# A change to a kernel

A Trainium2 kernel in raw Bass. Each change is traced through the code before it is run; then its result is given, and at the end why.

## The inputs

From the reference program:

~~~python
D_MODEL = 2048
BATCH = 1
SEQ = 256
DEPTH = 2
GRID_W = 64
CTX_LEN = 256
N_MIXERS = 2
N_HEADS = 16
N_KV_HEADS = 4
HEAD_DIM = D_MODEL // N_HEADS
KV_GROUP = N_HEADS // N_KV_HEADS
KV_DIM = N_KV_HEADS * HEAD_DIM
QKV_DIM = D_MODEL + 2 * KV_DIM
ROPE_THETA = 10000.0
Q_BLOCK = 128
N_FOURIER_GROUPS = 8
FOURIER_GROUP_DIM = D_MODEL // N_FOURIER_GROUPS
D_FF = 4 * D_MODEL
N_MOD = 6
EPS = 1e-6
N_ATTN_LAYERS = (DEPTH + N_MIXERS - 1) // N_MIXERS
N_FOURIER_LAYERS = DEPTH // N_MIXERS
kernel_name = "hybrid_gqa_fourier_dit_block"
_drawn_inputs = setup_inputs
def setup_inputs(seed: int = 0) -> dict:
    key = jax.random.key(seed)
    ks = jax.random.split(key, 16)
    f32 = jnp.float32
    def normal(k, shape, std):
        return jax.random.normal(k, shape, f32) * std
    return {
        "x": normal(ks[0], (BATCH, SEQ, D_MODEL), 1.0),
        "c": normal(ks[1], (BATCH, D_MODEL), 1.0),
        "ctx": normal(ks[2], (BATCH, CTX_LEN, D_MODEL), 1.0),
        "c_ctx": normal(ks[3], (D_MODEL,), 1.0),
        "ada_w": normal(ks[4], (DEPTH, D_MODEL, N_MOD * D_MODEL), 0.02),
        "ada_b": normal(ks[5], (DEPTH, N_MOD * D_MODEL), 0.05),
        "norm_mix_g": 1.0 + normal(ks[6], (DEPTH, D_MODEL), 0.02),
        "norm_mlp_g": 1.0 + normal(ks[7], (DEPTH, D_MODEL), 0.02),
        "attn_w_qkv": normal(ks[8], (N_ATTN_LAYERS, D_MODEL, QKV_DIM), D_MODEL ** -0.5),
        "attn_q_norm_g": 1.0 + normal(ks[9], (N_ATTN_LAYERS, HEAD_DIM), 0.02),
        "attn_k_norm_g": 1.0 + normal(ks[10], (N_ATTN_LAYERS, HEAD_DIM), 0.02),
        "attn_w_o": normal(ks[11], (N_ATTN_LAYERS, D_MODEL, D_MODEL), D_MODEL ** -0.5),
        "fourier_w_o": normal(ks[12], (N_FOURIER_LAYERS, D_MODEL, D_MODEL), D_MODEL ** -0.5),
        "mlp_w1": normal(ks[13], (DEPTH, D_MODEL, D_FF), D_MODEL ** -0.5),
        "mlp_w2": normal(ks[14], (DEPTH, D_FF, D_MODEL), D_FF ** -0.5),
        "final_norm_g": 1.0 + normal(ks[15], (D_MODEL,), 0.02),
    }
def setup_inputs(seed=0):
    import zlib
    import numpy as np
    out = dict(_drawn_inputs(seed))
    spreads = {}
    factors = {'norm_mix_g': 8.0,
     'norm_mlp_g': 2.786,
     'attn_q_norm_g': 8.0,
     'attn_k_norm_g': 8.0,
     'final_norm_g': 2.774}
    for name, (base, spread) in spreads.items():
        noise = np.random.default_rng([zlib.crc32(name.encode()), seed]).standard_normal(out[name].shape)
        drawn = base * np.exp(spread * noise) if base else spread * noise
        out[name] = __import__('jax').numpy.asarray(drawn.astype(out[name].dtype))
    for name, factor in factors.items():
        out[name] = (out[name] * factor).astype(out[name].dtype)
    return out
~~~

## The kernel

This version passes the check below. Parts that the changes do not touch are left out, as marked.

~~~python
from contextlib import ExitStack
import numpy as np
import concourse.bass as bass
from concourse import mybir
F32 = mybir.dt.float32
F32R = mybir.dt.float32r
ALU = mybir.AluOpType
ACT = mybir.ActivationFunctionType
AX_X = mybir.AxisListType.X
P = 128
D = 2048
KT = D // P
# ... lines 13 to 16 left out
GRID_W = 64
EPS = 1e-6
ROOT_D = float(D) ** 0.5
ROOT_HD = float(HD) ** 0.5
SCALE = float(HD) ** -0.5
NC = 1024
RAW = 3
SPLIT = 4
LOOKAHEAD = 4
QKV = 48
P_WO = (24, 168)
P_UP = (40, 184)
P_DOWN = (104, 248)
SUMS = [(0, 2), (0, 3), (0, 4), (1, 0), (0, 5), (1, 1), (1, 2), (1, 4), (1, 3), (1, 5)]
ROWS = {6: 0}
GATES = {0: 0, 4: 1, 9: 2}
GATE_ADDS = ({84: 4}, {108: 9})
COLS = {3: 0, 5: 1, 7: 2, 8: 3}
LAID = {3: 6, 5: 7, 7: 8, 8: 9}
DOWN_STEPS = {2 + 9 * j // 4: (6 + j // 16, j % 16) for j in range(32)} | {73 + 35 * j // 16: (8, j) for j in range(16)}
UP_STEPS = {0: (3, 4, 5), 1: (9,)}
ADA_AFTER = ((-3, -2, -1, 1, 3, 5, 7, 9), (1, 2, 4, 5, 7, 8, 10, 11), (1, 2, 4, 5, 7, 8, 10, 11))
ADA_BANK = (6, 7, 6, 7)
FIRST_ON_VECTOR = (2, 5, 8, 11, 14)
LINE_BANK = (4, 6, 2, 6)
MIX_BANK = (0, 4, 2, 6)
def step_slices(l):
    if l == 0:
        return {(0, 43, 84)[j] + ((12, 12, 11)[j] * t) // 5: (v, t) for j, v in enumerate(UP_STEPS[0]) for t in range(KT)}
    return {6 * t: (9, t) for t in range(KT)}
def turns(l):
    return {42: 3, 82: 4, 122: 5} if l == 0 else {106: 9}
def picks(l):
    return {45: 3, 125: 5} if l == 0 else {}
def products_before(p):
    if p < 6:
        return 16 * (p // 3) + (0, 4, 8)[p % 3]
    g, i = p // 6, p % 6
    return 16 * (g + 1) + ((0, 2, 4, 6, 8, 12) if g < 3 else (0, 4, 8, 10, 12, 14))[i]
def slot_used(s):
    p = s // 2
    return products_before(p + 1) if p < 23 else 80
def column_block(p):
    return p % 6 if p < 18 else (4, 5, 0, 1, 2, 3)[p - 18]
def product_at(r):
    p = max(p for p in range(24) if products_before(p) <= r)
    j = r - products_before(p)
    if p >= 6:
        return p, column_block(p), j
    if p % 3 < 2:
        return p, 2 * (p % 3) + j // 2, j % 2
    return p, 4 + j // 2 % 2, j // 4 * 2 + j % 2
def product_bank(r):
    if r < 32:
        return r % 5
    return (r - 16) % 6 if r < 64 else (0, 1, 3, 4, 5, 0, 1, 3, 4, 5, 0, 1, 3, 0, 1, 3)[r - 64]
def bank_before(r):
    return max(m for m in range(r) if product_bank(m) == product_bank(r))
X_BANK = (0, 1, 2, 3, 4, 5, 4, 5)
def group_tiles(c):
    return slice(2 * c, 2 * c + 2) if c < 2 else slice(4 * c - 4, 4 * c)
def start_slot(n):
    return 3 + n if n < 4 else (n - 4) % 3
def vector_slot(i):
    if i < 8:
        return (7, 3)[i % 2]
    if 16 <= i < 48:
        return early_slot(i - 16)
# ... lines 85 to 93 stand in the diff
def tensor_count(j):
    return 32 + sum(p <= j for p in EARLY_TENSOR[0] + EARLY_TENSOR[1]) + (j >= KT)
def folded(v):
    return 32 + sum(len(EARLY_TENSOR[w]) + 1 for w in range(v))
def vector_halves(j):
    return 2 * (EARLY_VECTOR[0] + EARLY_VECTOR[1]).index(j) + 2
def start_count(n):
    return sum(start_slot(m) == start_slot(n) for m in range(n + 1))
def vector_count(i):
    return sum(start_slot(m) == vector_slot(i) for m in range(32)) + sum(vector_slot(m) == vector_slot(i) for m in range(i + 1))
def summed_before(i):
    return i if i < 16 else i - 32
BLOCKED = (0, 2)
HEADS_AT = (1, 3, 7, 9, 11, 13)
ROTATE_AT = (0, 2, 5, 7, 9, 11)
SQUARES_AT = (0, 1, 2, 3, 4, 5)
WOVEN_SPLITS = (4, 8, 11, 12, 16, 21, 22, 25, 29, 33, 36)
WO_BANKS = (0, 1, 4, 5, 6, 7, 0, 1)
def ops_at(q):
    return tuple((j, 1) for j in range(8)) if q in BLOCKED else ((0, 2), (2, 2), (4, 2), (6, 1), (7, 1))
def ops_before(q):
    return sum(len(ops_at(p)) for p in range(q))
def full_before(q):
    return sum(4 if p in BLOCKED else 7 for p in range(q))
def norm_count(q, tt, b):
    return 7 * (q // 2) + 4 * tt + b + 1 - (tt == 1 and b > 1)
def hT_count(q, i):
    return 16 * (q // 2) + 2 * i + 2 - (q // 2 + 1)
def row_count(v, b):
    return 4 * ROWS[v] + b + 1
def row_full(v):
    return row_count(v, 3)
V_C, V_CC, V_MIX, V_MLP = 0, 16, 32, 64
TOKENS = np.concatenate([np.arange(P), np.arange(T - 1, P - 1, -1)])
N_MISC = 96
def layer_block(nc, x, c, ctx_in, c_ctx, ada_w, ada_b, norm_mix_g, norm_mlp_g, w_qkv, q_g, k_g, w_o,
                fourier_w, w1, w2, final_g, ident_in, rope_in, dft_in, out):
    stack = ExitStack()
    base = [(nc.sbuf_base + 31) // 32 * 32]
    def place(name, shape, dt, at):
        return nc.alloc_sbuf_tensor_at(name, shape, dt, offset=at)
    def sb(name, shape, dt=F32):
        at = base[0]
        base[0] += (int(np.prod(shape[1:])) * 4 + 31) // 32 * 32
        return place(name, shape, dt, at)
    x_tm = sb("x_tm", [P, 2, D])
    hh_at = base[0]
    hh = sb("hh", [P, KT, 2, T], F32R)
    xT = place("xT", [P, KT, 2, T], F32, hh_at)[:, :, 1, :]
    h_hi, h_lo = hh[:, :, 0, :], hh[:, :, 1, :]
    shared = base[0]
    base[0] += 65536
    raw = sb("raw", [P, RAW, 2, NC])
    w_hi = sb("w_hi", [P, SPLIT, NC], F32R)
    w_lo = sb("w_lo", [P, SPLIT, NC], F32R)
    ada_raw_at = base[0]
    ada_raw = sb("ada_raw", [P, 2, D])
    ada_sum_at = base[0]
    ada_sum = sb("ada_sum", [P, D])
    g_row = sb("g_row", [P, D])
    ident = sb("ident", [P, P])
    ones = sb("ones", [P, P])
    bias_col = sb("bias_col", [P, 192])
    mod_col = sb("mod_col", [P, 192])
    modc_col = sb("modc_col", [P, 32])
    misc = sb("misc", [P, N_MISC])
    silu = sb("silu", [P, KT, 32])
    ada_rows = sb("ada_rows", [P, 2 * T])
# ... lines 162 to 228 left out
    ps = stack.enter_context(nc.psum_tensor("ps", [P, 8, 512], F32))
# ... lines 230 to 273 left out
    early_ready = sem("early_ready")
# ... lines 275 to 458 left out
                         y_rows[:, tt, 512 * b:512 * (b + 1)]).then_inc(out_done, 16)
        for b in range(4):
            sp.wait_ge(fin_act, b + 1)
            store(0, b)
        for b in range(2):
            sp.wait_ge(fin_dve, b + 1)
            store(1, b)
            sp.wait_ge(fin_act, 5 + b)
            store(1, 2 + b)
        sp.wait_ge(out_done, 16 * 8)
    @block.gpsimd
    def _(pool):
        def load_start(n):
            if n >= 7:
                pool.wait_ge(ada_mm, n - 2)
            if n == 4:
                pool.wait_ge(ctx_rows_in, 16)
            if n < 8:
                dst, src = ring(start_slot(n)).rearrange("p (k c) -> p k c", k=8), first_v[n // 4, n % 4 // 2, n % 2]
            else:
                dst, src = ring(start_slot(n)).rearrange("p (k c) -> p k c", k=4), start_v[n // 8, n % 8 // 4, n % 4]
            pool.dma_start(dst, src).then_inc(ada_in[start_slot(n)], 16)
        def load_vector(i):
            lay, m = SUMS[i // KT]
            if i < 2:
                pool.wait_ge(prod_done, 32)
            elif i == 8:
                pool.wait_ge(ada_mm, 32)
            elif i == 9:
                pool.wait_ge(ada_mm, 30)
            elif i < 16:
                pool.wait_ge(ada_used, i - 1)
            elif i < 18:
                pool.wait_ge(prod_done, 64)
            elif i == 18:
                pool.wait_ge(ada_used, 7)
            elif i == 19:
                pool.wait_ge(ada_mm, 31)
            elif i < 22:
                pool.wait_ge(ada_mm, tensor_count(i - 18))
            elif i == 22:
                pool.wait_ge(prod_done, 80)
            elif i == 23:
                pool.wait_ge(ada_mm, tensor_count(6))
            elif i in (24, 26):
                pool.wait_ge(ada_used, 15 + (i - 24) // 2)
            elif i == 25:
                pool.wait_ge(ada_mm, tensor_count(5))
            elif i in (27, 29):
                pool.wait_ge(head_T, 11 + (i - 27) // 2)
            elif i < 50:
                j = before_early(i - 16) if i < 48 else 29 + 2 * (i - 48)
                if j in EARLY_VECTOR[j // KT]:
                    pool.wait_ge(early_used, vector_halves(j))
                else:
                    pool.wait_ge(ada_mm, tensor_count(j))
            else:
                pool.wait_ge(ada_used, i - 33)
            if i in (9 * KT, 9 * KT + 1):
                pool.wait_ge(slice_done, 2 * P_DOWN[0] - QKV + 128)
            pool.dma_start(ring(vector_slot(i)), ada_v[lay][m, i % KT]).then_inc(ada_in[vector_slot(i)], 16)
        for n in range(19):
            load_start(n)
        load_vector(0)
        load_vector(1)
        for a in range(6):
            load_start(19 + 2 * a)
            load_start(20 + 2 * a)
            load_vector(2 + a)
        load_start(31)
        for i in (8, 9, 16, 17, 10, 11, 18, 12, 19, 20, 21, 13, 14, 22, 23, 15):
            load_vector(i)
        for i in (*range(24, 41), 42, 44, 46, 41, 43, 45, *range(47, 160)):
            load_vector(i)
    @block.scalar
    def _(act):
        def split_hi(s):
            piece = s // 2
            act.wait_ge(raw_in[piece % RAW], 16 * (piece // RAW + 1))
            down = [s - 2 * first for first in P_DOWN if 120 <= s - 2 * first < 128]
            if down and down[0] >= 124:
                act.wait_ge(slice_done, s - 2 * SPLIT + 1 - QKV)
            elif down and down[0] < 122:
                act.wait_ge(slice_done, s - down[0] + 112 - QKV)
            elif down:
                act.wait_ge(ada_used, summed_before(9 * KT if s < 2 * P_UP[1] else 10 * KT))
            elif s >= QKV + SPLIT:
                act.wait_ge(slice_done, s - SPLIT + 1 - QKV)
            elif s >= SPLIT:
                act.wait_ge(prod_done, slot_used(s - SPLIT))
            act.activation(w_slot(s)[0], raw[:, piece % RAW, s % 2, :], ACT.Copy).then_inc(hi_ready, 1)
        def accumulator(cb, tt):
            return (k_acc[:, tt, :], v_acc[:, tt, :])[cb - 4] if cb >= 4 else q_acc[:, tt, 512 * cb:512 * (cb + 1)]
        act.dma_start(vec_rows[0:16, 3, :], c[0].rearrange("(t p) -> t p", p=P)).then_inc(c_in, 16)
        act.dma_start(vec_rows[16:32, 3, :], c_ctx.rearrange("(t p) -> t p", p=P)).then_inc(c_in, 16)
        for tt in range(2):
            act.dma_start(x_tm[:, tt, :], x[0, tt * P:(tt + 1) * P, :]).then_inc(x_in, 16)
        for l in range(2):
            act.dma_start(vec_rows[0:96, l, :], ada_b[l].rearrange("(t p) -> t p", p=P)).then_inc(small_in, 16)
        act.dma_start(vec_rows[0:32, 2, :], norm_mix_g.rearrange("l (t p) -> (l t) p", p=P)).then_inc(small_in, 16)
        act.dma_start(vec_rows[32:64, 2, :], norm_mlp_g.rearrange("l (t p) -> (l t) p", p=P)).then_inc(small_in, 16)
        act.wait_ge(c_ready, 1)
        act.activation(sig[:, :], misc[:, 0:32], ACT.Sigmoid).then_inc(sig_ready, 1)
        act.wait_ge(eps_set, 4)
        def square_in(st):
            if st < 2:
                act.wait_ge(x_in, 32)
            else:
                act.wait_ge(ctx_rows_in, 16)
            src = x_tm if st < 2 else c_rows
            for b in range(4):
                j = 4 * st + b
                if j >= 2:
                    act.wait_ge(xs_done, j - 1)
                act.activation(sq_in[:, j % 2, :], src[:, st % 2, 512 * b:512 * (b + 1)], ACT.Square,
                               accum_out=ss_in[:, j:j + 1]).then_inc(xs_done, 1)
        def root_in(st):
            act.wait_ge(xss_ready, st + 1)
            act.activation(rst_in[:, st, 1:2], rst_in[:, st, 0:1], ACT.Sqrt,
                           bias=eps_col[:, 1:2]).then_inc(xroot_ready, 1)
        for st in range(2):
            square_in(st)
            root_in(st)
        def x_out(i):
            act.wait_ge(x_T, i + 1)
            act.activation(xT[:, 2 * i:2 * i + 2, :], ps[:, X_BANK[i], :].rearrange("p (a t) -> p a t", a=2),
                           ACT.Copy).then_inc(x_T_out, 1)
        def rows_out(c):
            act.wait_ge(ada_mm, 4 * c + 4 if c < 2 else 8 * c)
            if c:
                act.wait_ge(col_mm, c)
            act.activation(ada_rows[:, :], ps[:, ADA_BANK[max(c - 1, 0)], :], ACT.Copy).then_inc(rows_copied, 1)
        shaped = [0]
        def shape(c, n):
            src, dst, shift = ((xT, h_hi, mod_col), (ctxT, hc_hi, modc_col))[n]
            kts = group_tiles(c)
            act.wait_ge(a_ready, 2 * c + n + 1)
            if n == 1:
                act.wait_ge(ctx_T_out, 1 if c < 2 else 8)
            for kt in range(kts.start, kts.stop):
                act.activation(src[:, kt, :], src[:, kt, :], ACT.Identity, bias=shift[:, kt:kt + 1],
                               scale=a_col[:, n, kt:kt + 1]).then_inc(mod_done, 1)
            shaped[0] += kts.stop - kts.start
            act.wait_ge(mod_done, shaped[0])
# ... lines 603 to 955 left out
    def _(dve):
# ... lines 957 to 960 left out
        def ada_step(v, t):
# ... lines 962 to 965 left out
            if t == 0:
# ... lines 967 to 975 left out
                elif before in COLS:
# ... lines 977 to 1008 left out
        def gain_tm(q, g0, col, v):
            if v in COLS:
                dve.wait_ge(mod_ready, COLS[v] + 1)
            else:
                dve.wait_ge(early_ready, 2)
# ... lines 1014 to 1023 left out
        nc.vector.memset(ones[:, :], 1.0).then_inc(ones_set, 1)
# ... lines 1025 to 1128 left out
        def q_epilogue(b, tt):
            if b >= 1:
                dve.wait_ge(head_sq_done, 4 * (5 + 2 * b + tt))
            elif tt == 0:
# ... lines 1133 to 1193 left out
                        split_lo(42)
                        split_lo(43)
                    k_epilogue(r - 68)
                if p == 21 and r == 74:
                    q_epilogue(0, 0)
                add_product(r)
                if g < 3 and r % 16 == (11, 12, 12)[g]:
                    take_mods(g + 1)
                if g < 3 and r % 16 == 13:
                    lower(g + 2, 0)
                if g < 3 and r % 16 == 15:
                    lower(g + 2, 1)
        q_epilogue(0, 1)
        add_product(76)
        split_lo(46)
        split_lo(47)
        def early_sum(j, half):
            slot, v = vector_slot(16 + j), j // KT
            cols = slice(1024 * half, 1024 * (half + 1))
            dst, col = (spare[7], ada_sum)[v][:, cols], silu[:, j % KT, 0:1]
            dve.wait_ge(ada_in[slot], 16 * vector_count(16 + j))
            first = j == EARLY_VECTOR[v][0]
            if first and v == 0:
                dve.wait_ge(ada_mm, tensor_count(7))
            elif first:
                dve.wait_ge(gate_T, 1)
            if first:
                ins = nc.vector.tensor_scalar(dst, ring(slot)[:, cols], col, None, ALU.mult)
            else:
                dve.wait_ge(early_used, vector_halves(j) - 2)
                ins = nc.vector.scalar_tensor_tensor(dst, ring(slot)[:, cols], col, dst, ALU.mult, ALU.add)
            ins.then_inc(early_used, 1)
        def take_early(v):
            dve.wait_ge(col_mm, 5 + v)
            cols = slice(48 + 16 * (v - 1), 64 + 16 * (v - 1))
            nc.vector.tensor_tensor(mod_col[:, cols].rearrange("p (j f) -> p j f", j=4),
                                    ps[:, 2, 0:16].rearrange("p (f j) -> p j f", j=4),
                                    bias_col[:, cols].rearrange("p (j f) -> p j f", j=4), ALU.add).then_inc(early_ready, 1)
        for n in range(38):
            if n < 32:
                h, tt = n // 2, n % 2
                dve.wait_ge(score_ready, n + 1)
                step(nc.vector.tensor_reduce(nmax[:, n, 0:1], ps[:, 4 + n % 2, :], AX_X, ALU.max))
                nc.vector.scalar_tensor_tensor(nmax[:, n, 1:2], nmax[:, n, 0:1], -1.0, q_rs[:, h, tt:tt + 1], ALU.mult,
                                               ALU.mult).then_inc(max_ready, 1)
            m = n - 1
            if 0 <= m < 32:
                dve.wait_ge(exp_ready, m + 1)
                step(nc.vector.reciprocal(nmax[:, m, 3:4], nmax[:, m, 2:3]))
                nc.vector.tensor_scalar(inverse[:, m % 3, :], ident[:, :], nmax[:, m, 3:4], None, ALU.mult).then_inc(prob_ready, 1)
            if n in (1, 2, 4):
                add_product(76 + (1, 2, 3)[n // 2])
            if n == 16:
                gate_add(0, 7)
            if n in WOVEN_SPLITS:
                split_lo(QKV + WOVEN_SPLITS.index(n))
            if n == 0:
                ada_step(0, 11)
            if n in ROTATE_AT:
                q_epilogue(1 + ROTATE_AT.index(n) // 2, ROTATE_AT.index(n) % 2)
            if n >= 5 and n % 2 == 1 and n < 37:
                h = (n - 5) // 2
                dve.wait_ge(o_hi_ready, h + 1)
                nc.vector.tensor_tensor(h_lo[:, h, :], ps[:, 7, 0:T], h_hi[:, h, :].bitcast(F32), ALU.subtract).then_inc(o_ready, 1)
            if n in (1, 3, 6, 10):
                ada_step(0, 12 + (1, 3, 6, 10).index(n))
            if n == 7:
                dve.wait_ge(q_root, 2)
# ... lines 1262 to 1268 stand in the diff
            tt, nb, bank = bank_at(q, j)
            cols = slice(512 * nb, 512 * (nb + n))
            last, op = j + n - 1, ops_at(q).index((j, n))
            if q in BLOCKED and tt == 0:
                dve.wait_ge(bank_full, full_before(q) + j // 2 + 1)
            elif q in BLOCKED:
                dve.wait_ge(slice_done, 2 * P_WO[q // 2] - QKV + 8 * (j // 2 + 1))
            elif last < 7:
                dve.wait_ge(bank_full, full_before(q) + last + 1)
            else:
                dve.wait_ge(slice_done, (2 * P_WO[1] + 32 if q == 2 else 2 * P_DOWN[q // 2] + 128) - QKV)
            if j == 0:
                if q == 2:
                    dve.wait_ge(row_ready, row_full(6))
                else:
                    dve.wait_ge(gate_in, 256 * (GATES[(0, 4, 6, 9)[q]] + 1))
            buf = gated[q == 1][:, op % 2, 0:512 * n]
            nc.vector.tensor_tensor(buf.rearrange("p (a t) -> p a t", a=n), ps[:, bank:bank + n, :],
                                    (ada_sum if q == 2 else g_row)[:, cols].rearrange("p (a t) -> p a t", a=n), ALU.mult).then_inc(gated_ready, 1)
            dve.wait_ge(gated_ready, ops_before(q) + op + 1)
            nc.vector.tensor_tensor(x_tm[:, tt, cols], x_tm[:, tt, cols], buf, ALU.add).then_inc(x_blk, n)
        def total(q, tt):
            count, n = ((6, 4), (6, 4))[tt] if q in BLOCKED else ((1, 2), (4, 3))[tt]
            dve.wait_ge(sq_done, ops_before(q) + count)
            nc.vector.tensor_reduce(rstd[:, tt, 0:1], ss[:, 5 * tt:5 * tt + n], AX_X, ALU.add).then_inc(ss_ready, 1)
        def invert(q, tt):
            dve.wait_ge(root_ready, 2 * q + tt + 1)
            ins = nc.vector.reciprocal(rstd[:, tt, 1:2], rstd[:, tt, 1:2])
            if q == 3 or q in BLOCKED and tt == 1:
                ins.then_inc(inverted, 1)
                dve.wait_ge(inverted, q // 2 + 1 if q in BLOCKED else tt + 3)
            elif q == 1:
                ins.then_inc(token_scale, 1)
                dve.wait_ge(token_scale, tt + 1)
            else:
                step(ins)
        def normed(q, tt, b):
            cols = slice(512 * b, 512 * (b + 1))
            nc.vector.tensor_scalar(xn[:, tt, cols], x_tm[:, tt, cols], rstd[:, tt, 1:2], None, ALU.mult).then_inc(xn_ready, 1)
        def h_split(q, i):
            c0 = 4 * q + i
            dve.wait_ge(hT_ready, hT_count(q, i))
            nc.vector.tensor_copy(h_hi[:, 2 * i:2 * i + 2, :], hT[:, i % 4]).then_inc(h16_ready, 1)
            dve.wait_ge(h16_ready, c0 + 1)
            nc.vector.tensor_tensor(h_lo[:, 2 * i:2 * i + 2, :], hT[:, i % 4], h_hi[:, 2 * i:2 * i + 2, :].bitcast(F32),
                                    ALU.subtract).then_inc(hl_ready, 1)
        def first_tile(q):
            shift = mod_col[:, 48 * q + 48:48 * q + 64]
            dve.wait_ge(xT_ready, 4 * q + 1)
            dve.wait_ge(a_ready, 11 + q)
            nc.vector.tensor_scalar(hT[:, 0, 0, :], ps[:, 4, 0:T], a_col[:, q + 2, 0:1], shift[:, 0:1], ALU.mult,
                                    ALU.add).then_inc(first_shaped, 1)
            for k in range(2):
                if k == 0:
                    dve.wait_ge(first_shaped, q // 2 + 1)
                else:
                    dve.wait_ge(hT_ready, hT_count(q, 0))
                nc.vector.tensor_copy(h_hi[:, k, :], hT[:, 0, k, :]).then_inc((h16_first, h16_ready)[k], 1)
                dve.wait_ge((h16_first, h16_ready)[k], (q // 2 + 1, 4 * q + 1)[k])
                nc.vector.tensor_tensor(h_lo[:, k, :], hT[:, 0, k, :], h_hi[:, k, :].bitcast(F32),
                                        ALU.subtract).then_inc((hl_first, hl_ready)[k], 1)
        def lower_x(n):
            src, hi, lo = split_part(n)
            dve.wait_ge(xs_hi, n + 1)
            nc.vector.tensor_tensor(lo, src, hi.bitcast(F32), ALU.subtract).then_inc(xs_lo, 1)
        def lower_lines(tt):
            dve.wait_ge(pos_hi, tt + 1)
            nc.vector.scalar_tensor_tensor(dft_lo[:, tt, 0:T], dft[:, tt, 0:T], rstd[:, tt, 1:2], dft_hi[:, tt, 0:T].bitcast(F32),
# ... lines 1337 to 1360 left out
        def stage_end(q, next_first, middle=None):
            if q in BLOCKED:
                total(q, 0)
                total(q, 1)
# ... lines 1365 to 1385 left out
            total(q, 0)
# ... lines 1387 to 1400 left out
            total(q, 1)
# ... lines 1402 to 1421 left out
        for l in range(2):
# ... lines 1423 to 1440 left out
            if l == 0:
                for i in range(20):
                    split_lo(60 + i)
                    for j, half in LATE_SUMS.get(i, ()):
                        early_sum(j, half)
# ... lines 1446 to 1517 left out
    def _(pe):
        mm = nc.tensor.matmul
        def three(dst, w_h, w_l, m_h, m_l, start, stop):
            mm(dst, w_h, m_h, start=start, stop=False, skip_group_check=True)
            mm(dst, w_h, m_l, start=False, stop=False, skip_group_check=True)
            return mm(dst, w_l, m_h, start=False, stop=stop, skip_group_check=True)
        def tile_out(bank0, j):
            return ps[:, bank0 + j // 2, (j % 2) * T:(j % 2 + 1) * T]
        def product(r):
            p, cb, tt = product_at(r)
            c = r // 16
            if r < 5:
                pe.wait_ge(x_T_out, (1, 2, 3, 4, 7)[r])
            elif r == 33:
                pe.wait_ge(ctx_T_out, 7)
            else:
                pe.wait_ge(*flushed(bank_before(r)))
            hi, lo = (h_hi, h_lo) if tt < 2 else (hc_hi, hc_lo)
            pe.wait_ge(h_ready, 2 * c + 1 + tt // 2)
            tok = slice((tt % 2) * P, (tt % 2 + 1) * P)
            kts = group_tiles(c)
            n = kts.stop - kts.start
            for k in range(n):
                sl, b = (2 * p + k // 2, k % 2) if n == 4 else (2 * p + k, cb % 2)
                w = slice(512 * b, 512 * (b + 1))
                pe.wait_ge(lo_ready, sl + 1)
                ins = three(ps[:, product_bank(r), :], hi[:, kts.start + k, tok], lo[:, kts.start + k, tok], w_hi[:, sl % SPLIT, w],
                            w_lo[:, sl % SPLIT, w], k == 0, k == n - 1)
            ins.then_inc(prod_done, 1)
        def first_piece(n):
            slot, m, q = start_slot(n), n % 4 // 2, n % 2
            pe.wait_ge(ada_in[slot], 16 * start_count(n))
            if n == 4:
                pe.wait_ge(start_mods, 2)
            w = ring(slot).rearrange("p (k c) -> p k c", k=8)
            for k in range(8):
                j = 32 * (k % 4)
                ins = mm(ps[j:j + 32, 6, m * T:(m + 1) * T], silu[:, 8 * q + k, :], w[:, k, :], start=(q == 0 and k < 4),
                         stop=(q == 1 and k >= 4), skip_group_check=True)
            ins.then_inc(ada_mm, 1)
        def first_cols(c):
            pe.wait_ge(rows_copied, c + 1)
            pe.wait_ge(pick_ready, 2)
            for f in range(4):
                ins = mm(ps[:, 6, 2 * f:2 * f + 2], ada_rows[:, f * P:(f + 1) * P], pick_first[:, :], start=True, stop=True)
            ins.then_inc(col_mm, 1)
        def ada_piece(n):
            g, q = n // 8, n % 8
            slot = start_slot(n)
            pe.wait_ge(ada_in[slot], 16 * start_count(n))
            if n == 8:
                pe.wait_ge(ctx_T_out, 8)
            elif q == 0:
                pe.wait_ge(start_mods, 4 * g - 4)
            w = ring(slot).rearrange("p (k h c) -> p k h c", k=4, h=2)
            m, q = q // 4, q % 4
            for k in range(4):
                for h in range(2):
                    j = 32 * (2 * (k % 2) + h)
                    ins = mm(ps[j:j + 32, ADA_BANK[g], m * T:(m + 1) * T], silu[:, 4 * q + k, :], w[:, k, h, :],
                             start=(q == 0 and k < 2), stop=(q == 3 and k >= 2), skip_group_check=True)
            ins.then_inc(ada_mm, 1)
        def ada_cols(g):
            pe.wait_ge(rows_copied, g + 2)
            for f in range(4):
                ins = mm(ps[:, ADA_BANK[g], 4 * f:4 * f + 4], ada_rows[:, f * P:(f + 1) * P], pick[:, :], start=True, stop=True)
            ins.then_inc(col_mm, 1)
        def early_piece(j):
            slot, v = vector_slot(16 + j), j // KT
# ... lines 1587 to 1603 stand in the diff
            pe.wait_ge(rows_copied, 5 + v)
            heads = ident[:, :].rearrange("p (j r) -> p j r", r=32)[:, :, 0]
            for f in range(4):
                ins = mm(ps[:, 2, 4 * f:4 * f + 4], ada_rows[:, f * P:(f + 1) * P], heads, start=True, stop=True)
            ins.then_inc(col_mm, 1)
        def turn_heads(i, bank):
            pe.wait_ge(epi_done, i + 1)
            if i < 4:
                src = k_acc[:, i, :]
            else:
                b, tt = (i - 4) // 2, i % 2
                src = q_acc[:, tt, 512 * b:512 * (b + 1)]
            for h in range(4):
                ins = nc.tensor.transpose(ps[:, bank, h * P:(h + 1) * P], src[:, h * HD:(h + 1) * HD], ident[:, :])
            ins.then_inc(head_T, 1)
        def block_unit(q, j, k):
            tt, b, bank = bank_at(q, j)
            s = 2 * P_WO[q // 2] + 8 * b + k // 2
            pe.wait_ge(lo_ready, s + 1)
            tok, w = slice(tt * P, (tt + 1) * P), slice(512 * (k % 2), 512 * (k % 2 + 1))
            ins = three(ps[:, bank, :], h_hi[:, k, tok], h_lo[:, k, tok], w_hi[:, s % SPLIT, w], w_lo[:, s % SPLIT, w], k == 0,
                        k == KT - 1)
            if tt == 0 and k == KT - 1:
                ins.then_inc(bank_full, 1)
            if tt == 1 and k % 2 == 1:
                ins.then_inc(slice_done, 1)
        def block_last(q):
            for k in range(8):
                for tt in range(2):
                    block_unit(q, 6 + tt, k)
            for tt in range(2):
                for k in range(8, KT):
                    block_unit(q, 6 + tt, k)
        def turn_col(v, bank):
            pe.wait_ge(ada_used, summed_before(KT * v) + KT)
            for f in range(KT):
                ins = mm(ps[:, bank, f:f + 1], sum_of(v)[:, f * P:(f + 1) * P], ones[:, 0:1], start=True, stop=True)
            ins.then_inc(col_T, 1)
        def lay_rows(v, bank):
            pe.wait_ge(ada_used, summed_before(KT * v) + KT)
            for j in range(4):
                ins = mm(ps[32 * j:32 * j + 32, bank, :], ones[:, 0:32], sum_of(v)[:, 512 * j:512 * (j + 1)], start=True, stop=True,
                         skip_group_check=True)
            ins.then_inc(rows_T, 1)
        def pick_cols(v, bank):
            pe.wait_ge(rows_copied, LAID[v] + 2)
            heads = ident[:, :].rearrange("p (j r) -> p j r", r=32)[:, :, 0]
            for f in range(4):
                ins = mm(ps[:, bank, 4 * f:4 * f + 4], rows_of(v)[:, f * P:(f + 1) * P], heads, start=True, stop=True)
            ins.then_inc(col_T, 1)
        def lay_gate(v, bank):
            pe.wait_ge(ada_used, summed_before(KT * v) + KT)
            for j in range(4):
                ins = mm(ps[32 * j:32 * j + 32, bank, :], ones[:, 0:32], sum_of(v)[:, 512 * j:512 * (j + 1)], start=True, stop=True,
                         skip_group_check=True)
            ins.then_inc(gate_T, 1)
        def turn_row(v, blocks, bank0):
            pe.wait_ge(biased, ROWS[v] + 1)
            for b in blocks:
                mm(ps[:, bank0 + b, :], ones[:, :], sum_of(v)[:, 512 * b:512 * (b + 1)], start=True, stop=True).then_inc(row_T, 1)
        def bank_of(tt, nb):
            return ps[:, 4 * (1 - tt) + nb, :]
        def rows_bank(s, k, tt, nb, start, stop, frees=0):
            tok, cols = slice(tt * P, (tt + 1) * P), slice(512 * (nb % 2), 512 * (nb % 2 + 1))
            hi, lo = w_slot(s)
            ins = mm(bank_of(tt, nb), h_hi[:, k % KT, tok], hi[:, cols], start=start, stop=False)
            if frees:
                ins.then_inc(slice_done, frees)
            mm(bank_of(tt, nb), h_hi[:, k % KT, tok], lo[:, cols], start=False, stop=False)
            return mm(bank_of(tt, nb), h_lo[:, k % KT, tok], hi[:, cols], start=False, stop=stop)
# ... lines 1674 to 1709 left out
        def up_slice(l, blk, p):
            s = 2 * P_UP[l] + 8 * blk + p
            pe.wait_ge(lo_ready, s + 1)
            for a in range(2):
# ... lines 1714 to 1716 left out
                for j in range(4):
# ... lines 1718 to 1720 left out
                    if k and j % 2:
                        mm(ps[:, bank, 0:T], w_lo[:, s % SPLIT, w], h_hi[:, k, :], start=False, stop=False, skip_group_check=True)
                        ins = mm(both, w_hi[:, s % SPLIT, w], hh[:, k, :, :], start=False, stop=(k == KT - 1), skip_group_check=True)
                    else:
                        mm(both, w_hi[:, s % SPLIT, w], hh[:, k, :, :], start=(k == 0), stop=False, skip_group_check=True)
                        ins = mm(ps[:, bank, 0:T], w_lo[:, s % SPLIT, w], h_hi[:, k, :], start=False, stop=(k == KT - 1),
# ... lines 1727 to 1769 left out
        for r in range(77):
# ... lines 1771 to 1773 left out
                turn_input(7)
            if 9 <= r < 12:
                turn_ctx(2 * r - 18)
                turn_ctx(2 * r - 17)
            if r == 11:
                turn_ctx(6)
                turn_ctx(7)
            if 8 <= r < 12:
                first_piece(r - 4)
            if r == 12:
                first_cols(1)
            g, j = r // 16 - 1, r % 16
            if 0 <= g < 3 and j in ADA_AFTER[g]:
                ada_piece(8 * (g + 1) + ADA_AFTER[g].index(j))
            if 13 <= r < 16:
                ada_piece(8 + ADA_AFTER[0].index(j - 16))
            if 0 <= g < 3 and j == (11, 12, 12)[g]:
                ada_cols(g + 1)
            if r == 73:
                pe.wait_ge(start_mods, 16)
                turn_heads(0, 6)
                turn_heads(1, 7)
                early_piece(0)
            if r == 74:
                pe.wait_ge(head_T_out, 1)
                turn_heads(2, 6)
                pe.wait_ge(head_T_out, 2)
                turn_heads(3, 7)
                early_piece(1)
        pe.wait_ge(head_T_out, 3)
        turn_heads(4, 6)
        early_piece(2)
        pe.wait_ge(head_T_out, 4)
        turn_heads(5, 7)
        def score(n):
            h, tt = n // 2, n % 2
            if n == 0:
                pe.wait_ge(head_T_out, 5)
            elif n == 1:
                pe.wait_ge(head_T_out, 6)
            elif n % 8 == 0:
                pe.wait_ge(head_T_out, 6 + n // 4)
            if n < 2:
                pe.wait_ge(acc_add, 57 + n)
            else:
                pe.wait_ge(exp_ready, n - 1)
            mm(ps[:, 4 + n % 2, :], qT[:, h, tt * P:(tt + 1) * P], kT[:, h // 4, :], start=True, stop=True).then_inc(score_ready, 1)
        score(0)
        early_piece(3)
        for n in range(38):
            if n + 1 < 32:
                score(n + 1)
            if n in (0, 1, 3):
                product(77 + (n + 1) // 2)
            if n >= 6:
                if n == 6:
                    pe.wait_ge(acc_add, 64)
                if n % 2 == 0:
                    pe.wait_ge(o_ready, (n - 6) // 2 + 1)
                block_unit(0, n % 2, (n - 6) // 2)
            if n == 2:
                early_piece(4)
                early_piece(5)
            if n in (6, 9):
                early_piece(4 + n // 3)
            if n in (11, 13, 15, 17):
                early_piece(n - 3)
            if n == 21:
# ... lines 1842 to 1849 stand in the diff
                if m >= 5:
                    pe.wait_ge(probT_out, m - 1)
                elif m >= 1:
                    pe.wait_ge(probT_out, m)
                else:
                    pe.wait_ge(head_T_out, 5)
                for st in range(4):
                    ins = mm(ps[:, turned_bank(m), st * P:(st + 1) * P], prob[:, m % 3, st * P:(st + 1) * P], inverse[:, m % 3, :],
                             start=True, stop=True)
                ins.then_inc(probT_ready, 1)
            if n == 15:
                pe.wait_ge(o_ready, 6)
                lay_gate(0, 7)
            if n >= 4 and n % 2 == 0 and n < 36:
                h = (n - 4) // 2
                if n == 16:
                    pe.wait_ge(gate_row, 1)
                pe.wait_ge(probT_out, 2 * h + 2)
                if h:
                    pe.wait_ge(o_ready, h)
                if n <= 14:
                    pe.wait_ge(head_T_out, 6 + sum(a < n for a in HEADS_AT))
                for st in range(4):
                    ins = mm(ps[:, 7, 0:T], v_acc[:, st, (h // 4) * HD:(h // 4 + 1) * HD], probT[:, h % 2, st, :], start=(st == 0),
                             stop=(st == 3))
                ins.then_inc(pv_ready, 1)
            if n in HEADS_AT:
                pe.wait_ge(head_T_out, 6 + HEADS_AT.index(n))
                if n >= 5:
                    pe.wait_ge(o_ready, (n - 3) // 2)
                turn_heads(6 + HEADS_AT.index(n), 7)
        for l in range(2):
            q = 2 * l
            if l == 1:
                def token_part(tt, part, kt):
                    if tt == 0:
                        return x0[:, part, kt * P:(kt + 1) * P]
                    return x1[:, kt // 4, part, (kt % 4) * P:(kt % 4 + 1) * P]
                def along_tokens(q, tt):
                    pe.wait_ge(pos_lo, tt + 1)
                    pe.wait_ge(xs_lo, (q // 2 + 1, (3, 3, 4, 5)[q])[tt])
                    for i in range(4):
                        kt = 4 * q + i
                        ins = three(lines_of(kt), token_part(tt, 0, kt), token_part(tt, 1, kt), dft_hi[:, tt, 0:T], dft_lo[:, tt, 0:T],
                                    tt == 0 and i % 2 == 0, tt == 1)
                        if tt == 1 and i % 2:
                            ins.then_inc(z_mm, 1)
                def along_channels(q):
                    pe.wait_ge(z_ready, 5 * q + 5)
                    lines_hi, lines_lo = (z[:, q % 2].rearrange("p (g k) h n -> p g k (h n)", k=2) for z in (z_hi, z_lo))
                    for a in range(2):
                        for part in range(2):
                            at = T + P * (2 * a + part)
                            cols, to = ((slice(0, P + 2), slice(0, P + 2)), (slice(P + 2, T + 2), slice(0, P)))[part]
                            for k in range(2):
                                ins = three(mixed(q)[:, a, :, to], dft_hi[:, k, at:at + P], dft_lo[:, k, at:at + P],
                                            lines_hi[:, :, k, cols], lines_lo[:, :, k, cols], part == 0 and k == 0, part == 1 and k == 1)
                    ins.then_inc(y_mm, 1)
                pe.wait_ge(x_blk, 8 + 4)
                along_tokens(0, 0)
                pe.wait_ge(mod_ready, COLS[8] + 1)
                along_tokens(1, 0)
                pe.wait_ge(x_blk, 8 + 6)
                turn_row(6, range(2), 0)
                pe.wait_ge(x_blk, 8 + 8)
                turn_row(6, range(2, 4), 0)
                along_tokens(0, 1)
                along_tokens(1, 1)
# ... lines 1918 to 1958 left out
            if l == 0:
                pe.wait_ge(early_ready, 2)
# ... lines 1961 to 2050 left out
~~~

## The check

Each version is built for the chip and then run in the instruction-level simulator with its race detector on. The run must end, and the outputs must be finite and agree with the reference within bounds. A version can fail by a data race, a semaphore race, a deadlock, NaN or inf, wrong values, a read of memory that it has not written, or a refusal by the build. The simulator fills memory that was never written with NaN and refuses most reads of bytes that still belong to an earlier tile.

## Change 1, to the kernel above

~~~diff
--- before.py
+++ after.py
@@ -85,9 +85,9 @@
     return i % 2
 def early_slot(j):
     return (4, 5, 7, 2, 7, 2, 10, 10, 0, 2, 1, 8, 0, 9, 1, 8)[j] if j < 16 else (9, 0, 8, 1)[j % 4]
-EARLY_TENSOR = ((0, 1, 2, 3, 4, 5, 6, 7, 8, 10, 12, 14), (17, 19))
-EARLY_VECTOR = ((9, 11, 13, 15), (16, 18, 20, 22, 24, 26, 28, 21, 23, 30, 25, 27, 29, 31))
-LATE_SUMS = {3: ((21, 0), (21, 1)), 4: ((23, 0),), 5: ((23, 1),), 6: ((30, 0),), 7: ((30, 1),), 8: ((25, 0),), 11: ((25, 1),),
+EARLY_TENSOR = ((0, 1, 2, 3, 4, 5, 6, 7, 8, 10, 12, 14), ())
+EARLY_VECTOR = ((9, 11, 13, 15), (17, 16, 18, 20, 22, 24, 26, 28, 19, 21, 23, 30, 25, 27, 29, 31))
+LATE_SUMS = {0: ((19, 0), (19, 1)), 3: ((21, 0), (21, 1)), 4: ((23, 0),), 5: ((23, 1),), 6: ((30, 0),), 7: ((30, 1),), 8: ((25, 0),), 11: ((25, 1),),
              12: ((27, 0),), 13: ((27, 1),), 14: ((29, 0),), 15: ((29, 1),), 16: ((31, 0),), 19: ((31, 1),)}
 def before_early(j):
     return max(p for p in range(j) if early_slot(p) == early_slot(j))
@@ -1262,7 +1262,9 @@
                 step(nc.vector.reciprocal(q_rs[:, 4:16, :], q_rs[:, 4:16, :]))
             if n == 24:
                 take_early(1)
-            if 13 <= n < 21 or 23 <= n < 37:
+            if n in (21, 22):
+                early_sum(17, n - 21)
+            elif 13 <= n < 37:
                 early_sum((9 if n < 21 else 6) + (n - 13) // 2 * 2, (n - 13) % 2)
         split_lo(59)
         def gate_banks(q, j, n):
@@ -1587,17 +1589,17 @@
             pe.wait_ge(ada_in[slot], 16 * vector_count(16 + j))
             if j == 0:
                 pe.wait_ge(acc_add, 45)
-            if j == EARLY_TENSOR[1][0]:
-                pe.wait_ge(early_ready, 1)
             for b in range(4):
                 ins = mm(ps[32 * b:32 * b + 32, 2, :], silu[:, j % KT, :], ring(slot)[:, 512 * b:512 * (b + 1)],
                          start=(j == EARLY_TENSOR[v][0]), stop=False, skip_group_check=True)
             ins.then_inc(ada_mm, 1)
         def early_fold(v):
             pe.wait_ge(early_used, vector_halves(EARLY_VECTOR[v - 1][-1]))
+            if v == 2:
+                pe.wait_ge(early_ready, 1)
             total = (spare[7], ada_sum)[v - 1]
             for b in range(4):
-                ins = mm(ps[32 * b:32 * b + 32, 2, :], ones[:, 0:32], total[:, 512 * b:512 * (b + 1)], start=False, stop=True,
+                ins = mm(ps[32 * b:32 * b + 32, 2, :], ones[:, 0:32], total[:, 512 * b:512 * (b + 1)], start=(v == 2), stop=True,
                          skip_group_check=True)
             ins.then_inc(ada_mm, 1)
         def early_cols(v):
@@ -1842,8 +1844,6 @@
                 early_fold(1)
             if n == 23:
                 early_cols(1)
-            if n in (25, 27):
-                early_piece(n - 8)
             m = n - 1
             if 0 <= m < 32:
                 pe.wait_ge(prob_ready, m + 1)
~~~

### Trace

1. The diff, hunk by hunk.
   - Tables: pieces 17 and 19 leave `EARLY_TENSOR[1]`, which becomes empty. They join `EARLY_VECTOR[1]`, with 17 first and 19 after 28. `LATE_SUMS` gains key 0 with both halves of 19. These feed `tensor_count`, `folded`, `vector_halves` and the waits on `ada_mm` and `early_used`.
   - Vector loop: `early_sum(17, ·)` at n = 21 and 22, into `ada_sum` from ring slot 0.
   - `early_piece` loses its `early_ready` wait. `early_fold(2)` gains it, and its matmuls into PSUM bank 2 take `start=True`.
   - Tensor loop: `early_piece(17)` and `early_piece(18+1)` at n = 25 and 27 go away.

2. Counts from the new tables. `tensor_count(j)` is 32 plus the pieces of `EARLY_TENSOR` up to j, plus 1 from j = 16. The 12 pieces of v = 0 and the first fold make 45. `folded(1)` is 32 + 13 = 45 and `folded(2)` is 46, which matches fold 2 being the only further `ada_mm` increment in this group. `vector_halves` becomes: 9→2, 11→4, 13→6, 15→8, 17→10, 16→12, 18→14, 20→16, 22→18, 24→20, 26→22, 28→24, 19→26, 21→28, 23→30, 30→32, 25→34, 27→36, 29→38, 31→40.

3. Does the Vector engine issue the sums in that order? n = 13 to 20 gives 9 + (n-13)//2*2, so 9, 11, 13, 15 with two halves each. n = 21 and 22 give 17. n = 23 and 24 give 6 + 10 = 16, with halves 0 and 1. n = 31 and 32 give 6 + 18 = 24. n = 35 and 36 give 28. After the loop, `split_lo(60 + i)` with i = 0 is followed by 19, then 21 at i = 3. Each non-first sum waits `vector_halves(j) - 2`: for 16 that is 10, for 19 it is 24. The order and the thresholds agree.

4. Is the start of `ada_sum` two trips earlier safe? `first = j == EARLY_VECTOR[v][0]` holds for 17 in both halves, so both use `tensor_scalar` and overwrite. They wait `gate_T` at 1, raised by `lay_gate(0, 7)` at tensor n = 15 after its reads of `sum_of(0)`. The definition of `sum_of` is left out. The fold of v = 1 reads `spare[7]`, not `ada_sum`. The printed lines show no access to `ada_sum` left open there.

5. Bank 2 in fold 2. Previously piece 17 opened the group; now the fold has to. `start=(v == 2)` opens it in each of the four quadrants (32*b to 32*b+32), and the Trainium skill's PSUM page says the clearing region is the bank times the quadrants written, so the four matmuls do not clear each other. The wait `early_ready >= 1` puts the fold after `take_early(1)`, which read bank 2. For v = 1, `start=False` still adds onto the twelve pieces. This closes.

6. Who fills the ring for 17? `vector_slot(33)` is `early_slot(17)` = (9,0,8,1)[1] = 0. The load with i = 33 waits for the earlier user of slot 0, piece 12: `tensor_count(12)` = 32 + 11 = 43, reached by piece 12 at tensor n = 15. Loads before it in the pool queue: i = 31 needs sum 11 (4), i = 32 needs sum 13 (6, at n = 17 and 18). All precede n = 21. This closes.

7. Now the reloads of the slots that 17 and 19 used. For i = 37, piece 21, slot 0: `before_early(21)` is 17, now in `EARLY_VECTOR[1]`, so the wait is `early_used >= 10`. It is met after n = 22. For i = 36, piece 20: predecessor 16, wait 12, met at n = 24. For i = 38, piece 22: predecessor 18, wait 14, met at n = 26.

8. For i = 39, piece 23, slot (9,0,8,1)[3] = 1: `before_early(23)` is 19. Formerly `pool.wait_ge(ada_mm, tensor_count(19))` was met by `early_piece(19)` at n = 27. Now the branch `if j in EARLY_VECTOR[j // KT]` gives `pool.wait_ge(early_used, 26)`. The value 26 arrives only when both halves of 19 are done, which is after the whole 38-trip loop, at i = 0 of the late loop.

9. Does anything inside the 38-trip loop need a load queued behind i = 39? The pool order is `for i in (*range(24, 41), 42, 44, 46, 41, 43, 45, ...)`, so 39 comes before 40, 42 and 44. The load i = 40 is piece 24, slot 9. Vector n = 31 runs `early_sum(24, 0)`, which executes `dve.wait_ge(ada_in[9], 16 * vector_count(40))`. Slot 9 is used by pieces 13, 16, 20 and 24, so the count is at least 4, with load 40 itself the last one counted.

10. Could the wait be filled otherwise? `ada_in[9]` reaches its value only with load 40's 16, since `vector_count` includes m = 40. Load 40 sits behind the pool engine's own wait in the same instruction stream. `early_used` at that moment counts 9, 11, 13, 15, 17, 16, 18, 20, 22: nine sums, two halves each, 18. The pool wait wants 26. Even the three remaining sums 24, 26 and 28 would give only 24, and they cannot run. The only increments of `early_used` in the printed lines are `early_sum`'s, on the Vector queue, and sum 19 comes after n = 31 there.

11. The loop is therefore: pool holds at load 39 for sum 19; sum 19 is behind sum 24 on the Vector engine; sum 24 waits for load 40; load 40 is behind load 39. No timing changes this. The old odd loads 41, 43 and 45 are placed after 42, 44 and 46, but 39 was left in the plain range, and the diff does not touch that tuple.

12. Other places, briefly. `early_sum(19)` itself would find its data: i = 35, slot 1, predecessor 14, wait `tensor_count(14)` = 44, met at tensor n = 17. Left-out lines that might use `EARLY_TENSOR[1]` cannot be judged. No earlier fault was found in the bank 2 or `ada_sum` accesses.

13. Weighing: the cycle between the pool queue and the Vector queue is certain on every schedule and is met around n = 31, before any output can be stored. The forecast is that the kernel hangs there.

Verdict before the run: it deadlocks (chance of passing: 3 in 100).

### Result

The version deadlocked.

~~~text
DeadlockException: Deadlock detected!
simulate(): machine quiescent with 6 timeline(s) still parked — deadlock:
  Core 0: DVE waits for PL, PL waits for DVE.
  Core 0: DVE is stuck at I-5122 (EventSemaphore, just before kernel.py:1224): ada_in9 (Sem112) is 48 and must be >= 64. PL I-988 (DMACopy, kernel.py:519) would add 16, but comes 1 instruction after I-986, where PL is stuck; 1 more instruction would add to it.
  Core 0: PL is stuck at I-986 (DMACopy, kernel.py:519): early_used (Sem155) is 18 and must be >= 26. DVE I-5123 (TensorScalarPtr, kernel.py:1224) would add 1, but comes 1 instruction after I-5122, where DVE is stuck; 21 more instructions would add to it.
  Core 0: ACT is stuck at I-1926 (Activation, kernel.py:740): pv_ready (Sem182) is 14 and must be >= 15. PE I-9481 (Matmult, kernel.py:1873) would add 1, but comes 9 instructions after I-9471, where PE is stuck; 1 more instruction would add to it.
  Core 0: SP is stuck at I-223 (DMACopy, kernel.py:402): lo_ready (Sem161) is 57 and must be >= 58. DVE I-5132 (TensorTensor, kernel.py:960) would add 1, but comes 6 instructions after I-5122, where DVE is stuck; 566 more instructions would add to it.
  Core 0: PE is stuck at I-9471 (EventSemaphore, just before kernel.py:1857): prob_ready (Sem179) is 31 and must be >= 32. DVE I-5127 (TensorScalarPtr, kernel.py:1243) would add 1, but comes 3 instructions after I-5122, where DVE is stuck.
~~~

## Trying a fix

Steps 8 to 11 found this: DVE at ada_in9 48 of 64 is sum 24 awaiting load 40, and PL at early_used 18 of 26 is load 39 awaiting sum 19. Load 39 must follow every load the 38-trip loop needs; only the issue tuple has to move.

~~~diff
--- before.py
+++ after.py
@@ -529,5 +529,5 @@
         for i in (8, 9, 16, 17, 10, 11, 18, 12, 19, 20, 21, 13, 14, 22, 23, 15):
             load_vector(i)
-        for i in (*range(24, 41), 42, 44, 46, 41, 43, 45, *range(47, 160)):
+        for i in (*range(24, 39), 40, 42, 44, 46, 39, 41, 43, 45, *range(47, 160)):
             load_vector(i)
     @block.scalar
~~~

Loads 40, 42, 44 and 46 now wait for `early_used` 16, 18, 20 and 22, reached at n = 28, 30, 32 and 34, ahead of sums 24, 26 and 28. Load 39 then waits for 26, given by sum 19 at late i = 0, before sum 23 at i = 4. Order within each ring slot, and so every `vector_count`, is unchanged. The remaining risk is a fault in left-out lines touching `ada_sum` or bank 2 that the deadlock hid; it looks small. Chance of passing: 88 in 100.

The patched version passed the check.

The run confirms that the deadlock is gone; the patched version was not run on a chip. The patch cures the fault and keeps the whole change. Load 39 waits for `early_used` at 26, and the loads now ahead of it wait for at most 22, so none of their waits can still be open once load 39's own wait is met. The forecast's doubt about left-out uses of `ada_sum` and bank 2 rests on unseen lines, and the check found no fault there.

## Why change 1 failed

The deciding rule is from the code: each queue stops at its own wait, so a load that waits holds back every load behind it. In the first kernel the same order was safe because `early_piece(19)`, on the tensor queue at n = 27, freed slot 1 inside the loop. The Trainium skill's page "Debugging Trainium Hangs" lists unsatisfiable semaphore waits as a cause of hangs, so a chip would hang too (not run).

The trace in hindsight. The forecast of the trace was right, and steps 8 to 11 decided it. Step 9's "at least 4" is exactly 4. Stopping at n = 31 agrees with `prob_ready` at 31, since that trip's `prob_ready` increment comes before `early_sum`. Step 4 rested on the left-out `sum_of`, and step 12 set aside unseen uses of `EARLY_TENSOR[1]`. The deadlock left those doubts open in the failing run; the patched version keeps the same table and fold changes and passes the check.

To carry over. When a change moves the consumer of a ring slot to another engine or a later point, recompute the reload's wait and check that nothing which the new consumer must come after needs a load queued behind that reload.
